# A change to a kernel

A Trainium2 kernel in raw Bass. Each change is traced through the code before it is run; then its result is given, and at the end why.

## The inputs

From the reference program:

~~~python
D_MODEL = 1024
BATCH = 1
SEQ = 256
DEPTH = 1
GRID_W = 64
CTX_LEN = 256
N_HEADS = 6
QK_NOPE_DIM = 128
QK_ROPE_DIM = 64
V_HEAD_DIM = 128
Q_LORA_RANK = 384
KV_LORA_RANK = 256
MLA_WIDTH = N_HEADS * V_HEAD_DIM
FOURIER_GROUPS = 4
FOURIER_GROUP_DIM = 64
FOURIER_WIDTH = FOURIER_GROUPS * FOURIER_GROUP_DIM
MIX_WIDTH = MLA_WIDTH + FOURIER_WIDTH
IN_PROJ_WIDTH = FOURIER_WIDTH + Q_LORA_RANK + KV_LORA_RANK + QK_ROPE_DIM
ROPE_BASE = 10000.0
Q_BLOCK = 128
N_EXPERTS = 32
TOP_K = 4
D_FF = 1024
SWIGLU_LIMIT = 7.0
SWIGLU_ALPHA = 1.702
EXPERT_BLOCK = 128
RMS_EPS = 1e-6
N_MOD = 6
D_A = D_MODEL // 2
GMLP_GROUPS = 4
GMLP_CHUNK = 128
D_B = D_MODEL // 2
CONV_WIDTH = 31
HEAD_DIM = 64
N_HEADS_2 = D_MODEL // 128
D_C = N_HEADS_2 * HEAD_DIM
MOBA_BLOCK = 256
MOBA_TOPK = 3
Q_CHUNK = 128
N_BRANCH = 3
D_BRANCH = 512
W_IN_COLS = 3 * D_A + 3 * D_B + 4 * D_C + N_BRANCH * D_MODEL
ALPHA = (2 * DEPTH) ** 0.25
BETA = (8 * DEPTH) ** -0.25
LN_EPS = 1e-5
DEPTH_3 = 2
N_MOD_3 = 9
def setup_inputs(seed=0):
    out = dict(first_inputs(seed))
    for name, value in second_inputs(seed + 1).items():
        if name != "x":
            out[name + "_2"] = value
    for name, value in third_inputs(seed + 2).items():
        if name != "x":
            out[name + "_3"] = value
    return out
def setup_inputs(seed=0):
    import zlib
    import numpy as np
    out = dict(_drawn_inputs(seed))
    spreads = {}
    factors = {'norm_ffn_post': 2.742,
     'norm_q_lat': 6.343,
     'b_gate': 8.0,
     'b_up': 8.0,
     'b_down': 8.0,
     'mod_b_3': 5.453,
     'norm_g_3': 3.539,
     'pool_scale_3': 6.277,
     'diff_lambda_3': 8.0,
     'diff_subln_g_3': 7.573}
    for name, (base, spread) in spreads.items():
        noise = np.random.default_rng([zlib.crc32(name.encode()), seed]).standard_normal(out[name].shape)
        drawn = base * np.exp(spread * noise) if base else spread * noise
        out[name] = jnp.asarray(drawn.astype(out[name].dtype))
    for name, factor in factors.items():
        out[name] = (out[name] * factor).astype(out[name].dtype)
    return out
~~~

## The kernel

This version passes the check below. Parts that the changes do not touch are left out, as marked.

~~~python
from contextlib import ExitStack, contextmanager
import concourse.bass as bass
import numpy as np
from concourse import mybir
F32 = mybir.dt.float32
F32R = mybir.dt.float32r
I32 = mybir.dt.int32
ALU = mybir.AluOpType
ACT = mybir.ActivationFunctionType
AX = mybir.AxisListType.X
P = 128
D = 1024
SEQ = 256
TT = SEQ // P
# ... lines 15 to 18 left out
H_MLA, NOPE, ROPE, VDIM = 6, 128, 64, 128
# ... lines 20 to 22 left out
E, TOPK, DFF = 32, 4, 1024
# ... lines 24 to 26 left out
ROWS = 4
# ... lines 28 to 32 left out
WINDOWS = (2, 4, 8, 16)
# ... lines 34 to 43 left out
class Signal:
    def __init__(self, nc, name, unit=1):
        self.sem, self.unit = nc.alloc_semaphore(name=name), unit
        self.sent, self.seen, self.turn, self.base = 0, {}, 0, 0
    def up(self):
        self.sent += self.unit
        return self.sem, self.unit
    def own(self, back=0):
        return self.sem, self.turn + (self.sent - back * self.unit)
    def next(self, eng, n=1):
        who = eng.engine
        self.seen[who] = self.seen.get(who, self.base) + n * self.unit
        return self.sem, self.turn + self.seen[who]
# ... lines 57 to 65 left out
        before = [(s.sent, s.seen.get(eng.engine, s.base)) for s, _ in per_turn]
# ... lines 67 to 77 left out
class Core:
    def __init__(self, ctx, nc, ins, out):
        self.nc, self.ins, self.out, self.ctx = nc, ins, out, ctx
# ... lines 81 to 83 left out
        sb = lambda name, shape: ctx.enter_context(nc.sbuf_tensor(name, shape, F32))
        self.stage_signals, self.family_signals = [], {}
        self.x = sb("x", [P, TT, D])
        self.hT = sb("hT", [P, KT, SEQ])
# ... lines 88 to 114 left out
    def column(self, name, at=0, n=1):
        a = self.vec[name] + at
        return self.cols[:, a:a + n]
    def claim(self, pe, b):
        if self.filled[b].sent:
            pe.wait_ge(self.emptied[b].sem, self.filled[b].turn + self.filled[b].sent)
    def read(self, eng, b):
        return self.emptied[b].sem, self.filled[b].turn + self.filled[b].seen[eng.engine]
    def copied(self, pe, *banks):
        for b in banks:
            pe.wait_ge(self.emptied[b].sem, self.filled[b].turn + self.filled[b].sent)
class Stage:
    def __init__(self, core, name, family=None):
        self.core, self.nc, self.name, self.ctx, self.family = core, core.nc, name, ExitStack(), family
# ... lines 129 to 135 left out
    def sb(self, name, shape, dtype=F32):
        return self.ctx.enter_context(self.nc.sbuf_tensor(f"{self.name}_{name}", shape, dtype))
    def sem(self, name, unit=1):
        if self.family is not None and name in self.core.family_signals:
            signal = self.core.family_signals[name]
            signal.base, signal.seen = signal.sent, {}
            return signal
        signal = Signal(self.nc, f"{self.name}_{name}", unit)
        if self.family is not None:
            self.core.family_signals[name] = signal
        self.core.stage_signals.append(signal)
        return signal
# ... lines 148 to 151 left out
class RowTiles:
    def __init__(self, core, st, groups, home):
        self.core, self.tiles = core, []
# ... lines 155 to 160 left out
        for tile, landed, rows, _, group, a in self.tiles:
# ... lines 162 to 169 left out
    def tensor(self, pe, b, first, end):
        at = self.tiles[first][3]
        for tile, landed, rows, column, group, _ in self.tiles[first:end]:
# ... lines 173 to 180 left out
        self.core, self.nc, self.ins = core, core.nc, core.ins
# ... lines 182 to 195 left out
        nc, core = self.nc, self.core
# ... lines 197 to 225 left out
class SideSums:
    def __init__(self, st, w, first, n_pieces, acc, n_turns, slot=None, bias=None):
        self.st, self.rows, self.acc, self.first = st, KT // 2, acc, first
        self.per_turn = n_pieces // n_turns
        self.n_pieces, self.before, self.n_turns = n_pieces, n_pieces % n_turns, n_turns
# ... lines 231 to 241 left out
        self.turn = [(x, self.per_turn) for x in self.loads + self.w_used] + [(self.step, (2 * KT - 2) * self.per_turn)]
    def gpsimd(self, pool, ready=None):
        def load(s, cols):
            self.st.nc.gpsimd.dma_start(self.slot[s][:], self.w[:, s * self.rows:(s + 1) * self.rows, cols])\
                .then_inc(*self.w_in[s].up())
# ... lines 247 to 278 left out
class Norm:
    def __init__(self, st, x, hT, scale=None, shift=None, tag="", normalise=False, xn=None,
                 squared=False):
        self.st, self.x, self.hT, self.scale, self.shift = st, x, hT, scale, shift
        self.normalise, self.squared = normalise or scale is not None, squared
# ... lines 284 to 307 left out
        nc, core = self.st.nc, self.st.core
# ... lines 309 to 342 left out
        nc, core = self.st.nc, self.st.core
# ... lines 344 to 356 left out
    def tensor(self, pe, wait=True):
        nc, core = self.st.nc, self.st.core
# ... lines 359 to 374 left out
class RmsResidual:
    def __init__(self, st, banks, row, y, junk):
        self.st, self.banks, self.row, self.y, self.junk = st, banks, row, y, junk
        self.small = st.sb("post_small", [P, 4, TT])
        self.sq = st.sb("post_sq", [P, TT, 2])
        self.squared, self.total, self.root, self.inv, self.added = [st.sem(f"post_{n}") for n in (
            "squared", "total", "root", "inv", "added")]
    def parts(self):
# ... lines 383 to 385 left out
    def scalar(self, act):
        core, run = self.st.core, self.st.nc.scalar.activation
        core.load_root(act)
        for t, n, b, o in self.parts():
            act.wait_ge(*core.filled[b].next(act))
            run(self.junk[:, t, o], core.bank[b][:], ACT.Square, accum_out=self.sq[:, t, n:n + 1])\
                .then_inc(*self.squared.up())
# ... lines 393 to 397 left out
    def vector(self, dve):
        core, vec, small = self.st.core, self.st.nc.vector, self.small
        for t, n, b, o in self.parts():
            dve.wait_ge(*core.filled[b].next(dve))
            if n == 0:
                dve.wait_ge(*self.squared.next(dve, 2))
# ... lines 404 to 418 left out
def mla(core):
    nc, ins = core.nc, core.ins
    tab = ins["tables"]
    with Stage(core, "mla") as st:
# ... lines 423 to 481 left out
        with Stage(core, "mla_norm") as s0:
# ... lines 483 to 489 left out
            def _(sp):
# ... lines 491 to 495 left out
                for which in range(2):
                    sp.dma_start(brows[which:P:32, :], ins["b_mod"][0:4, :]).then_inc(*brows_in.up())
# ... lines 498 to 563 left out
        with Stage(core, "mla_heads") as s1:
# ... lines 565 to 585 left out
            post = RmsResidual(s1, (3, 4, 5, 6), apost, hidden, ctx_x)
# ... lines 587 to 602 left out
            at = {}
# ... lines 604 to 610 left out
            def free(what):
                return core.emptied[at[what][0]].up()
            def taken(eng, *whats):
                for what in whats:
                    b, n = at[what]
# ... lines 616 to 618 left out
            def _(pe):
                bank = core.bank
                for half in range(2):
                    pe.wait_ge(*w_in_in[half].next(pe))
                    for t in range(TT):
                        for n in range(2):
# ... lines 625 to 627 left out
                            for k in range(4 * half, 4 * half + 4):
                                last = nc.tensor.matmul(bank[b][:, 0:448], core.hT[:, k, t * P:(t + 1) * P],
# ... lines 630 to 646 left out
                for k in range(KT):
                    for s, src in enumerate((core.hT, ctx_hT)):
# ... lines 649 to 723 left out
                def turn(p):
                    taken(pe, ("rope", p))
                    core.claim(pe, 2)
                    fill(nc.tensor.matmul(bank[2][:, SEQ:], table("turn1"), rot[:, 0, :], start=True, stop=True),
                         2, ("turned", p))
# ... lines 729 to 736 left out
                def scores(p):
# ... lines 738 to 741 left out
                    for t in range(TT):
                        mine = slice(t * P, (t + 1) * P)
# ... lines 744 to 747 left out
                        for i in range(2):
                            b, rows = 3 + 2 * i + t, slice(i * ROPE, (i + 1) * ROPE)
# ... lines 750 to 796 left out
                turn(0)
# ... lines 798 to 807 left out
                turn(1)
# ... lines 809 to 814 left out
                turn(2)
# ... lines 816 to 822 left out
                early, late = (0, 1, 2, 3, 6, 7), (4, 5)
                out(0, early)
                values(2)
                out(1, early)
# ... lines 827 to 829 left out
                out(2, early + late)
                out(3, early + late)
# ... lines 832 to 834 left out
            def _(sp):
# ... lines 836 to 853 left out
                sp.dma_start(apost, ins["norm_attn_post"].partition_broadcast(P)).then_inc(*gain_in.up())
# ... lines 855 to 859 left out
                for m in range(2):
                    core.experts_w.load(sp, 0, m)
            @block.vector
            def _(dve):
# ... lines 864 to 892 left out
                for b in (5, 7):
                    src = ready(dve, ("ctx", b))
                    for h in range(2):
                        j = 2 * (b - 4) + h
                        op = vec.tensor_scalar(ctx_hT[:, j, :], src[:, h * SEQ:(h + 1) * SEQ], core.mod1[:, 3, j:j + 1],
                                               core.mod1[:, 2, j:j + 1], ALU.mult, ALU.add)
# ... lines 899 to 986 left out
                vec.tensor_copy(core.mod1[:, 4, :], src[:, 0:KT])
                vec.scalar_tensor_tensor(core.mod1[:, 5, :], src[:, KT:2 * KT], 1.0, pre["norm_ffn_pre"],
# ... lines 989 to 996 left out
                post.vector(dve)
            @block.scalar
            def _(act):
# ... lines 1000 to 1018 left out
                for t in range(TT):
                    src = ready(act, ("px", t, 1))
                    run(px[:, t, 448:], src[:, 0:448], ACT.Copy).then_inc(*free(("px", t, 1)))
                    if t == 0:
                        for b in (4, 6):
                            src = ready(act, ("ctx", b))
                            for h in range(2):
                                j = 2 * (b - 4) + h
                                op = run(ctx_hT[:, j, :], src[:, h * SEQ:(h + 1) * SEQ], ACT.Identity,
                                         scale=core.mod1[:, 3, j:j + 1], bias=core.mod1[:, 2, j:j + 1])
# ... lines 1029 to 1054 left out
                def exponents(p):
                    for i, t in BLOCKS:
                        n = (2 * p + i) * TT + t
                        act.wait_ge(*top.next(act))
                        run(prob[i][:, t, :], core.bank[at["scores", p, i, t][0]][:], ACT.Exp, bias=soft[:, 1, n:n + 1],
# ... lines 1060 to 1084 left out
                take_turned(2)
                for b in (3, 4, 5, 6):
                    core.filled[b].catch_up(act, 1)
                post.scalar(act)
class FirstItem:
    def __init__(self, st):
        self.h_rows = st.sb("h_rows", [P, TT, D])
# ... lines 1092 to 1099 stand in the diff
    return slice(first, first + (P - 1) * ROWS + 1, ROWS)
def route(core, item, gatesT, info, first_slot, expert_of, weights_of, n_items, ends_of, weights):
    nc, ins = core.nc, core.ins
    N = ITEMS + 1
    with Stage(core, "route") as st:
        wr, br = st.sb("wr", [P, KT, E]), st.sb("br", [P, E])
# ... lines 1106 to 1112 stand in the diff
        top8 = st.sb("top8", [P, TT, 8])
        some, need, neg_top, total, inv = [st.sb(n, [P, TT]) for n in ("some", "need", "neg_top", "total", "inv")]
        rounds, ends, past = [st.sb(n, [P, E]) for n in ("rounds", "ends", "past")]
        over_by = st.sb("over_by", [P, E, 4])
        column = st.sb("column", [P, 3])
        diagonal = st.sb("diagonal", [P, 2, N])
        owner = st.sb("owner", [P, N])
        step, topped, exped, gated, masked, chosen, listed = [st.sem(n) for n in (
            "step", "topped", "exped", "gated", "masked", "chosen", "listed")]
        logits_copied, x_copied, xs_done = st.sem("logits_copied"), st.sem("x_copied"), st.sem("xs_done")
        by_expert = lambda a: a.rearrange("p t e -> p e t")
        block = st.block()
        @block.sync
        def _(sp):
            table = lambda name, n: ins["tables"][:, AT[name]:AT[name] + n]
            sp.dma_start(wr[:], ins["w_router"].rearrange("(k p) n -> p k n", p=P)).then_inc(*w_in.up())
            sp.dma_start(br[:], ins["b_router"].partition_broadcast(P)).then_inc(*b_in.up())
# ... lines 1130 to 1140 stand in the diff
            norm.tensor(pe, wait=False)
            pe.wait_ge(*w_in.next(pe))
            core.claim(pe, 4)
            for k in range(KT):
                if k % 2 == 0:
                    core.copied(pe, k // 2)
                last = nc.tensor.matmul(bank[4][0:E, 0:SEQ], wr[:, k, :], core.hT[:, k, :],
# ... lines 1148 to 1150 left out
            pe.wait_ge(*logits_copied.next(pe))
# ... lines 1152 to 1155 left out
            for t in range(TT):
                for n in range(2):
                    b = 2 * t + n
                    core.claim(pe, b)
                    for j in range(4):
                        last = nc.tensor.transpose(bank[b][:, j * P:(j + 1) * P],
                                                   core.hT[:, 4 * n + j, t * P:(t + 1) * P], core.ident[:])
# ... lines 1163 to 1179 left out
            for t in range(TT):
                for n in range(2):
                    last = nc.tensor.matmul(bank[7][n * SLOTS:(n + 1) * SLOTS, :], item.choice[:, t, :],
                                            item.h_rows[:, t, n * 512:(n + 1) * 512], start=t == 0, stop=t == TT - 1)
# ... lines 1184 to 1190 left out
            for j in range(4):
                last = nc.tensor.transpose(bank[7][:, j * P:(j + 1) * P], item.x_rows[:, adjacent(j)], core.ident[:])
# ... lines 1193 to 1196 left out
        def _(act):
            run = nc.scalar.activation
            norm.scalar(act)
            def take(n):
                for b in (2 * n, 2 * n + 1):
                    act.wait_ge(*core.filled[b].next(act))
                    run(item.h_rows[:, n, b % 2 * 512:(b % 2 + 1) * 512], core.bank[b][:], ACT.Copy)\
# ... lines 1204 to 1214 left out
            run(item.x_rows[:], core.bank[7][:], ACT.Copy).then_inc(*core.emptied[7].up())
            act.wait_ge(*core.emptied[7].own())
            act.sem_inc(x_copied.up()[0], 1)
            act.wait_ge(*core.filled[7].next(act))
            run(item.xs[:], core.bank[7][:], ACT.Copy).then_inc(*core.emptied[7].up())
        @block.vector
        def _(dve):
# ... lines 1222 to 1227 left out
            norm.vector(dve)
# ... lines 1229 to 1232 left out
            dve.sem_inc(logits_copied.up()[0], 1)
# ... lines 1234 to 1269 left out
            for t in range(TT):
                op = vec.tensor_scalar(item.choice[:, t, :], item.slot_no[:, 0:SLOTS], info[:, 0, t:t + 1], None,
# ... lines 1272 to 1293 left out
            vec.tensor_scalar(owner[:], core.bank[4][:, 0:N], E - 1.0, None, ALU.min).then_inc(*core.emptied[4].up())
            dve.wait_ge(*core.read(dve, 4))
            vec.tensor_copy(weights_of[:], owner[:]).then_inc(*step.up())
class ExpertWeights:
    def __init__(self, st):
        self.nc, self.ins, self.parts = st.nc, st.core.ins, KT // ROWS
        self.all = st.sb("raw", [P, 3 * self.parts * ROWS * D])
# ... lines 1301 to 1308 stand in the diff
        self.nc.sync.dma_start(to, source.rearrange("o (p k) n -> p (o k) n", p=P)).then_inc(landed, 16)
    def load(self, sp, which, m, free=None):
        for q in range(self.parts):
            p = self.parts * m + q
# ... lines 1313 to 1323 stand in the diff
    PIECES = 3 * PARTS
    raw, landed = weights.raw, weights.landed
# ... lines 1326 to 1332 stand in the diff
        residual_of_y = RmsResidual(st, range(4), post, y, h_rows)
        post_ready = st.sem("post_ready")
        cur = st.sb("cur", [P, 2 * KT + 3 * TT + 2])
        LEAST = E
        items = nc.values_load(n_items[0:1, 0:1], min_val=LEAST, max_val=ITEMS)
        sem = lambda n: st.sem(n).sem
        used = [sem(f"used{i}") for i in range(PIECES)]
        g_copied, u_copied, y_copied = [sem(f"{n}_copied") for n in "guy"]
        g_turned, u_turned = sem("g_turned"), sem("u_turned")
# ... lines 1342 to 1349 left out
        G, U, Y, X = 4, 5, 6, 7
        turned = lambda b: core.bank[b][:].rearrange("p (j h s) -> p j h s", h=2, s=SLOTS)
        tiles = lambda a: a[:].rearrange("p (j h s) -> p j h s", h=2, s=SLOTS)
        def after(eng, semaphore, count):
            if not (isinstance(count, int) and count <= 0):
                eng.wait_ge(semaphore, count)
        def number(eng):
            return eng.value_load(n_items[0:1, 0:1], min_val=LEAST, max_val=ITEMS)
        def expert_at(eng, e):
            at = weights_of[0:1, e:e + 1] if isinstance(e, int) else weights_of[0:1, bass.ds(e, 1)]
            return eng.value_load(at, min_val=0, max_val=E - 1)
        def ended(eng, e):
            at = ends_of[0:1, e:e + 1] if isinstance(e, int) else ends_of[0:1, bass.ds(e, 1)]
# ... lines 1363 to 1404 stand in the diff
                        kt = ROWS * q + k
                        for h in range(2):
                            last = nc.tensor.matmul(bank[b][h * HALF:(h + 1) * HALF, :], stationary(kt),
                                                    raw[p][:, k, h * C:(h + 1) * C], start=kt == 0, stop=kt == KT - 1)
                    last.then_inc(used[p], 1)
            def gate(e, expert, q):
                product(expert, 0, G, lambda kt: tiles(xs)[:, kt % 4, kt // 4, :], [q])
            def up(e, expert):
                after(pe, u_taken, e)
                product(expert, 1, U, lambda kt: tiles(xs)[:, kt % 4, kt // 4, :])
            def down(expert, q):
                product(expert, 2, Y, lambda kt: tiles(act_s)[:, kt % 4, kt // 4, :], [q])
            def turn(count, rows, copied, b, done):
                after(pe, copied, count)
                for j in range(4):
                    last = nc.tensor.transpose(bank[b][:, j * P:(j + 1) * P], rows[:, adjacent(j)], core.ident[:])
                last.then_inc(done, 1)
            def gather(e):
                after(pe, choice_ready, e)
                after(pe, xs_ready, e - 1)
                for t in range(TT):
                    for n in range(2):
                        last = nc.tensor.matmul(bank[X][n * HALF:(n + 1) * HALF, :], choice[:, t, :],
                                                h_rows[:, t, n * C:(n + 1) * C], start=t == 0, stop=t == TT - 1)
# ... lines 1429 to 1435 left out
            def scatter(e, end=False):
                after(pe, spread_ready, e + 1)
                after(pe, y_copied, e + 1)
                for t in range(TT):
                    for h in range(2):
                        rows = slice(h * HALF, (h + 1) * HALF)
                        op = nc.tensor.matmul(bank[2 * t + h][:], spread[rows, t * P:(t + 1) * P], ys[rows, :],
                                              start=False, stop=end)
                        if end:
                            op.then_inc(*core.filled[2 * t + h].up())
            after(pe, xs_ready, 0)
            first = expert_at(pe, 0)
            for q in range(PARTS):
                gate(0, first, q)
            gather(1)
            up(0, first)
            turn(1, g_rows, g_copied, G, g_turned)
            turn(1, x_rows, x_copied, X, x_turned)
            turn(1, u_rows, u_copied, U, u_turned)
            pe.wait_ge(*item.bias_in.next(pe))
            for t in range(TT):
                for h in range(2):
                    core.claim(pe, 2 * t + h)
                    nc.tensor.matmul(bank[2 * t + h][:], gatesT[:, t * P:(t + 1) * P], bd[:, h * C:(h + 1) * C],
                                     start=True, stop=False)
            with pe.Fori(1, items) as e:
                after(pe, xs_ready, e)
                after(pe, g_taken, e)
                expert = expert_at(pe, e)
                for q in range(PARTS):
                    gate(e, expert, q)
# ... lines 1467 to 1471 left out
                turn(e + 1, g_rows, g_copied, G, g_turned)
                spreading(e - 1, Y, y_copied, e)
                up(e, expert)
                turn(e + 1, x_rows, x_copied, X, x_turned)
                turn(e + 1, u_rows, u_copied, U, u_turned)
# ... lines 1477 to 1481 left out
            for q in range(PARTS):
# ... lines 1483 to 1486 left out
        def _(act):
# ... lines 1488 to 1494 left out
            def take_y(e):
                after(act, used[PIECES - 1], e + 1)
                run(ys[:], bank[Y][:], ACT.Copy).then_inc(y_copied, 1)
            def take_g(e):
                after(act, used[PARTS - 1], e + 1)
                run(g_rows[:], bank[G][:], ACT.Copy).then_inc(g_copied, 1)
            def take_u(e):
                take_rows(e + 1)
                after(act, used[2 * PARTS - 1], e + 1)
                run(u_rows[:], bank[U][:], ACT.Copy).then_inc(u_copied, 1)
# ... lines 1505 to 1509 left out
            with act.Fori(1, items) as e:
# ... lines 1511 to 1517 left out
        def _(dve):
            bank, vec = core.bank, nc.vector
            def choose(e, at):
                after(dve, gathered, e - 1)
                for t in range(TT):
                    op = vec.tensor_scalar(choice[:, t, :], slot_no[:, 0:SLOTS], at[:, t:t + 1], None, ALU.is_equal)
# ... lines 1524 to 1527 left out
            bias = lambda name, mine: core.cols[:, bass.ds(mine * KT + core.vec[name], KT)]
            def owner(e, more=0):
                at = slice(e + more, e + more + 1) if isinstance(e, int) else bass.ds(e + more, 1)
                return dve.value_load(expert_of[0:1, at], min_val=0, max_val=E - 1 + more)
# ... lines 1532 to 1535 left out
            def expert(e, first):
# ... lines 1537 to 1542 left out
                vec.tensor_copy(cur[:, RANK:NEXT], row(info[:, bass.ds(mine, 1), :])).then_inc(own, 1)
                vec.tensor_copy(cur[:, NEXT:START], row(info[:, bass.ds(following, 1), 0:TT])).then_inc(own, 1)
                vec.tensor_copy(cur[:, START:], first_slot[:, e:e + 2] if first else first_slot[:, bass.ds(e, 2)])\
# ... lines 1546 to 1558 left out
                after(dve, g_turned, e + 1)
                vec.tensor_tensor(tiles(gate), turned(G), wide(cur[:, 0:KT]), ALU.add).then_inc(g_taken, 1)
# ... lines 1561 to 1572 left out
            expert(0, True)
            with dve.Fori(1, items) as e:
                expert(e, False)
            dve.wait_ge(*item.post_in.next(dve))
            vec.tensor_tensor(post[:], post[:], core.gate1[:, 1, :], ALU.mult).then_inc(*post_ready.up())
# ... lines 1578 to 1580 left out
def experts(core):
    nc, ins = core.nc, core.ins
    with Stage(core, "experts") as st:
        gatesT = st.sb("gatesT", [E, SEQ])
        y = core.hT[:].rearrange("p k n -> p (k n)").rearrange("p (t n) -> p t n", t=TT)
        info = st.sb("info", [P, E + 1, 2 * TT])
        first_slot = st.sb("first_slot", [P, ITEMS + 1])
        expert_of, weights_of = [st.sb(n, [P, ITEMS + 1], I32) for n in ("expert_of", "weights_of")]
        n_items = st.sb("n_items", [P, 1], I32)
        ends_of = st.sb("ends_of", [P, E], I32)
# ... lines 1591 to 1596 stand in the diff
def second(core):
    nc, ins = core.nc, core.ins
    tab = ins["tables"]
    with Stage(core, "second") as st:
        pT = core.big
        A_U, A_V, A_G, B_VAL, B_GLU, B_G, C_Q, C_K, C_V, C_G, MERGE = range(0, 44, 4)
        tiles = lambda a, n=4: pT[:, a:a + n, :]
# ... lines 1604 to 1607 left out
        ring = core.ring
        w_k = [ring[:, s, :].rearrange("p (k n) -> p k n", k=KT) for s in range(2)]
        w_out = [ring[:, s, :].rearrange("p (k n) -> p k n", k=4) for s in range(2)]
# ... lines 1611 to 1629 left out
        mixedT = core.hT
        slot_in = core.slot_in
        consts_in, branch_in, out_in, ln_in = [st.landed(n) for n in ("consts_in", "branch_in", "out_in", "ln_in")]
        norm = Norm(st, core.x, core.hT)
        S = {n: st.sem(n) for n in ("padded", "sig_glu", "conv", "silu_a", "silu_b", "silu_c", "var", "dev",
                                       "av_ready", "step", "z_ready", "neg_top", "exped", "prob_ready",
                                       "centred", "squared", "chan_var", "chan_dev", "scaled", "cv_ready", "yb_ready",
# ... lines 1637 to 1642 left out
        def _(sp):
            sp.dma_start(brow, ins["mod_b_3_row"][2 * D:3 * D].partition_broadcast(P)).then_inc(*brow_in.up())
            sp.dma_start(sg[:], ins["sg_w_2"].rearrange("g t s -> t g s")).then_inc(*consts_in.up())
            for i, name in enumerate(("v_ln_g_2", "v_ln_b_2", "sg_b_2")):
                sp.dma_start(rows[:, i, :], ins[name].partition_broadcast(P)).then_inc(*consts_in.up())
# ... lines 1648 to 1651 left out
            with turns(sp, W2 // 1024 - 1, (slot_in[0], 1), (slot_in[1], 1), (core.filled[1], 1),
                       (core.filled[3], 1)) as i:
                for s in range(2):
                    sp.wait_ge(*core.filled[1 + 2 * s].next(sp))
                    sp.dma_start(w_k[s], w_in[:, :, bass.ds(i * 1024 + (1024 + s * 512), 512)])\
# ... lines 1657 to 1667 left out
            for i, name in enumerate(("ln_g_2", "ln_b_2")):
                sp.dma_start(ln_rows[:, i, :], ins[name].partition_broadcast(P)).then_inc(*ln_in.up())
# ... lines 1670 to 1672 left out
        def _(pe):
            bank = core.bank
            norm.tensor(pe)
            def project(count, between=lambda b: None):
                with turns(pe, count, (slot_in[0], 1), (slot_in[1], 1), *[(core.filled[b], 1) for b in range(4)]):
                    for s in range(2):
                        pe.wait_ge(*slot_in[s].next(pe))
                        for q in range(2):
                            b = 2 * s + q
                            core.claim(pe, b)
                            for f in (2 * q, 2 * q + 1):
                                for k in range(KT):
                                    last = nc.tensor.matmul(bank[b][:, (f % 2) * SEQ:(f % 2 + 1) * SEQ],
                                                            w_k[s][:, k, f * P:(f + 1) * P], core.hT[:, k, :],
# ... lines 1687 to 1756 left out
            pe.wait_ge(*S["squared"].next(pe))
# ... lines 1758 to 1810 left out
        def _(act):
            bank, run = core.bank, nc.scalar.activation
            norm.scalar(act)
            def take(first, count, func):
                with turns(act, count, *[(core.filled[b], 1) for b in range(4)],
                           *[(core.emptied[b], 1) for b in range(4)]) as i:
                    for b in range(4):
                        act.wait_ge(*core.filled[b].next(act))
                        run(pT[:, bass.ds(i * 8 + (first + 2 * b), 2), :],
# ... lines 1820 to 1839 left out
            run(glu[:, :, 0:SEQ], tiles(B_GLU), ACT.Square).then_inc(*S["squared"].up())
# ... lines 1841 to 1860 left out
        def _(dve):
# ... lines 1862 to 1871 left out
            norm.vector(dve)
# ... lines 1873 to 2002 left out
            for t in range(TT):
                for n in range(2):
                    b, o = 2 * t + n, slice(n * 512, (n + 1) * 512)
# ... lines 2006 to 2013 left out
                for n in range(2):
                    o = slice(n * 512, (n + 1) * 512)
# ... lines 2016 to 2019 left out
class FfnWeights:
# ... lines 2021 to 2023 left out
        self.ins = core.ins
# ... lines 2025 to 2030 left out
    def slots(layer, which):
        return (0, 1) if which == 0 else (1, 0)
    def load_gu(self, sp, layer, which, s, at):
        w_gu = self.ins["ffn_w_gu_3"][layer, which].rearrange("(k p) n -> p k n", p=P)
        for m in range(2):
            sp.dma_start(self.wgu[:, s, m], w_gu[:, :, at(m * DFF3)]).then_inc(*self.gu_in[s].up())
    def load_wd(self, sp, layer, which, s, at):
        sp.dma_start(self.wd[:, s], self.ins["ffn_w_down_3"][layer, which][at(0), :]
                     .rearrange("(f p) n -> p f n", p=P)).then_inc(*self.wd_in[s].up())
    def step(self, n):
        return lambda o: slice(o + n * self.F, o + (n + 1) * self.F)
    def first_steps(self, sp, layer, which):
        for n, s in enumerate(self.slots(layer, which)):
            self.load_gu(sp, layer, which, s, self.step(n))
            self.load_wd(sp, layer, which, s, self.step(n))
class Seven:
    ORDER = ("p1", "p2", "p4", "p5", "p6", "p7", "p3")
    HALF = KT // 2
    def __init__(self, st, hT, turned, sums):
        self.st, self.nc, self.hT, self.t, self.s = st, st.nc, hT, turned, sums
        self.t_ready, self.summed, self.p1_ready = [st.sem(n) for n in ("t_ready", "summed", "p1_ready")]
        self.step = st.sem("seven_step")
    def vector_tokens(self, dve):
        core, half = self.st.core, self.HALF
        for b in range(4):
            dve.wait_ge(*core.emptied[b].ahead(1))
        b11, b12 = self.hT[:, 0:half, 0:P], self.hT[:, 0:half, P:]
        b21, b22 = self.hT[:, half:, 0:P], self.hT[:, half:, P:]
# ... lines 2059 to 2076 left out
    def tensor(self, pe, w, first):
        core, half, t, s, hT = self.st.core, self.HALF, self.t, self.s, self.hT
# ... lines 2079 to 2105 left out
        core = self.st.core
# ... lines 2107 to 2110 left out
        core, vec, step = self.st.core, self.nc.vector, self.step
# ... lines 2112 to 2134 left out
def ffn(core, layer, which, scale, shift, gate, beside=None, following=None, early=None, finish=()):
    nc, ins = core.nc, core.ins
    F = FfnWeights.F
    steps = DFF3 // F
    weights = core.ffn_weights
    wgu, wd, gu_in, wd_in = weights.wgu, weights.wd, weights.gu_in, weights.wd_in
    A, B = weights.slots(layer, which)
    with Stage(core, f"ffn{layer}{which}", "ffn") as st:
# ... lines 2143 to 2145 left out
        norm = Norm(st, core.x, core.hT, scale, shift,
                    xn=weights.spare[:, 0:TT * D].rearrange("p (t n) -> p t n", t=TT), squared=True)
# ... lines 2148 to 2163 left out
        def _(pool):
            if pool_row is not None:
                (gate_row, own), = [(g, o) for _, _, g, o in finish if o is not None]
                nc.gpsimd.dma_start(pool_row[:], own.partition_broadcast(P)).then_inc(*pool_row_in.up())
# ... lines 2168 to 2174 left out
        def _(sp):
            if early:
                early(sp)
            def load(s, at, to=(layer, which), down_used=None):
                sp.wait_ge(*core.filled[7].next(sp))
                weights.load_gu(sp, *to, s, at)
                sp.wait_ge(*(down_used or wd_used.next(sp)))
                weights.load_wd(sp, *to, s, at)
# ... lines 2183 to 2191 left out
        def _(pe):
            bank = core.bank
            norm.tensor(pe, wait=False)
            def up(s, first=False):
                pe.wait_ge(*gu_in[s].next(pe, 2))
                seven.tensor(pe, wgu[:, s], first)
# ... lines 2198 to 2258 left out
        def _(act):
# ... lines 2260 to 2276 left out
            for i, (part, _, gate_row, own) in enumerate(finish):
# ... lines 2278 to 2281 left out
                for h in range(2):
# ... lines 2283 to 2285 left out
                    if own is not None:
                        act.wait_ge(*core.read(act, b_of(n)))
                        act.sem_inc(raw_gate.up()[0], 1)
# ... lines 2289 to 2292 left out
        def _(dve):
# ... lines 2294 to 2324 left out
            for part, to, *_ in finish:
# ... lines 2326 to 2329 left out
                vec.tensor_copy(by_half(core.mod3[:, to, 2 * part, :]), columns[:, 0, 0]).then_inc(*step.up())
# ... lines 2331 to 2335 left out
class SevenDown:
    STRASSEN = 9
    BANK = {"p1": 0, "p2": 1, "p3": 2, "p4": 3, "p5": 4, "p6": 5, "p7": 6}
    OUT = (7, 0, 1, 5)
    def __init__(self, st, act, slots, landed, of_act, of_weights, scratch):
        self.st, self.nc, self.act, self.slots, self.landed = st, st.nc, act, slots, landed
        self.s, self.t, self.scratch = of_act, of_weights, scratch
        self.combined, self.used = st.sem("down_combined"), st.sem("down_used")
        self.p1_copied, self.step = st.sem("down_p1_copied"), st.sem("down_step")
        self.steps = act.shape[1]
    def parts(self, n):
# ... lines 2347 to 2349 left out
    def combine(self, dve, n):
# ... lines 2351 to 2356 left out
        if n >= 2:
            dve.wait_ge(*self.used.next(dve))
# ... lines 2359 to 2367 left out
    def tensor(self, pe, n):
        core, bank = self.st.core, self.st.core.bank
# ... lines 2370 to 2372 left out
        for name, left, right in (("p1", a(0, 0), b(0, 0)), ("p2", a(1, 0), b(1, 0)), ("p6", s[1], t[1]),
# ... lines 2374 to 2376 left out
            at = self.BANK[name]
# ... lines 2378 to 2380 left out
            if n == self.STRASSEN - 1:
                last.then_inc(*core.filled[at].up())
        if n < self.STRASSEN - 1:
            last.then_inc(*self.used.up())
    def tensor_rest(self, pe):
        core = self.st.core
# ... lines 2387 to 2389 left out
        for i, at in enumerate(self.OUT):
# ... lines 2391 to 2397 left out
            last.then_inc(*core.filled[at].up())
    def scalar(self, act):
        core = self.st.core
# ... lines 2401 to 2404 left out
        core, vec = self.st.core, self.nc.vector
# ... lines 2406 to 2438 left out
def ffn_late(core, layer, which, scale, shift, gate, early):
    nc, ins = core.nc, core.ins
    F = FfnWeights.F
    steps = DFF3 // F
    weights = core.ffn_weights
    wgu, wd, gu_in = weights.wgu, weights.wd, weights.gu_in
    A, B = weights.slots(layer, which)
    with Stage(core, f"ffn{layer}{which}", "ffn") as st:
# ... lines 2447 to 2449 left out
        ring = core.ring[:].rearrange("p s n -> p (s n)")
        u = ring[:, 4096:4096 + 6 * P].rearrange("p (i m n) -> p i m n", i=3, m=2)
        of_act = ring[:, 4864:4864 + 8 * P].rearrange("p (s i n) -> p s i n", s=2, i=4)
        norm = Norm(st, core.x, core.hT, scale, shift,
                    xn=weights.spare[:, 0:TT * D].rearrange("p (t n) -> p t n", t=TT), squared=True)
# ... lines 2455 to 2469 left out
        def _(sp):
# ... lines 2471 to 2488 left out
            for n in (7, 8, 9):
                sp.wait_ge(*down.used.next(sp))
                load_down(n)
        @block.tensor
        def _(pe):
            norm.tensor(pe, wait=False)
            def up(s, first=False):
                pe.wait_ge(*gu_in[s].next(pe, 2))
                seven.tensor(pe, wgu[:, s], first)
# ... lines 2498 to 2569 left out
def residual(core, dve, gate, junk, added, banks=range(4)):
# ... lines 2571 to 2578 left out
class PoolTables:
    def __init__(self, core, st):
        self.core, self.ins = core, core.ins
        G = len(WINDOWS)
        self.means, self.means_in = st.sb("pool_means", [P, TT, G, SEQ]), st.landed("means_in")
    def load(self, sp):
        G = len(WINDOWS)
        sp.dma_start(self.means[:], self.ins["tables"][:, AT["means"]:AT["means"] + TT * G * SEQ]
                     .rearrange("p (t g n) -> p t g n", t=TT, g=G)).then_inc(*self.means_in.up())
def pool_mixer(core, tables_of_pool, scale, shift, gate):
    nc, ins = core.nc, core.ins
    G = len(WINDOWS)
    with Stage(core, "pool") as st:
# ... lines 2592 to 2595 left out
        norm = Norm(st, core.x, dT, scale, shift, squared=True)
# ... lines 2597 to 2610 left out
        def _(pe):
# ... lines 2612 to 2614 left out
            pe.wait_ge(*norm.normed.next(pe, TT))
# ... lines 2616 to 2654 left out
def diff_attention(core, first_qk, qk_in, scale, shift, gate):
    nc, ins = core.nc, core.ins
    SC = DH3 ** -0.5
    with Stage(core, "diff") as st:
        wv = core.big[:].rearrange("p a b -> p (a b)")[:, 0:8192].rearrange("p (k n) -> p k n", k=KT)
        ring = core.ring[:].rearrange("p s n -> p (s n)")
# ... lines 2661 to 2666 left out
        turn = st.sb("turn", [P, P])
# ... lines 2668 to 2675 left out
        norm = Norm(st, core.x, core.hT, scale, shift, xn=ring[:, 5120:7168].rearrange("p (t n) -> p t n", t=TT),
                    squared=True)
# ... lines 2678 to 2680 left out
        S = {n: st.sem(n) for n in ("turned", "lam_sum", "lam_exp", "neg_top", "prob_ready", "o_taken", "o_sq",
                                       "o_mean", "o_root", "o_ready", "step", "added", "exped")}
# ... lines 2683 to 2689 left out
        def _(sp):
            for i, name in enumerate(("cos3", "sin3")):
                sp.dma_start(cs[:, i, :], ins["tables"][:, AT[name]:AT[name] + SEQ]).then_inc(*small_in.up())
            sp.dma_start(turn[:], ins["tables"][:, AT["turn3"]:AT["turn3"] + P]).then_inc(*small_in.up())
# ... lines 2694 to 2703 left out
        def _(pe):
            bank = core.bank
            norm.tensor(pe, wait=False)
# ... lines 2707 to 2891 left out
        def _(dve):
# ... lines 2893 to 2932 left out
            def take_o(h):
# ... lines 2934 to 2940 left out
                dve.sem_inc(S["o_taken"].up()[0], 1)
# ... lines 2942 to 3015 left out
def third(core):
    w = core.ins["mod_w_3"]
    with Stage(core, "third") as st:
# ... lines 3019 to 3021 left out
        with Stage(core, "pool_tables") as s1:
            tables_of_pool = PoolTables(core, s1)
            with Stage(core, "layer0") as s0:
                sums = s0.sb("sums", [P, 6 * PIECE])
                ffn(core, 0, 0, *part(0, 0), (w[0], 3, 6, sums, b_row(0)), following=(0, 1),
                    early=tables_of_pool.load,
# ... lines 3028 to 3045 left out
        def load_gain(sp):
            sp.dma_start(gain[:], core.ins["final_g_3"].partition_broadcast(P)).then_inc(*gain_in.up())
# ... lines 3048 to 3059 left out
    nc, ins = core.nc, core.ins
    with Stage(core, "first") as st:
        core.mod1, core.gate1 = st.sb("mod1", [P, 6, KT]), st.sb("gate1", [P, 2, D])
        core.cpad = st.sb("cpad", [P, KT, 32])
        core.experts_w = ExpertWeights(st)
# ... lines 3065 to 3068 left out
        core = Core(ctx, nc, ins, out)
# ... lines 3070 to 3079 left out
def tables():
# ... lines 3081 to 3089 left out
    turn = np.zeros((ROPE, ROPE))
# ... lines 3091 to 3105 left out
    first, last = [np.stack([np.clip(n + o * w // 2, 0, SEQ) for w in WINDOWS]) for o in (-1, 1)]
# ... lines 3107 to 3113 left out
    c64, s64, turn = np.ones((DH3, SEQ)), np.zeros((DH3, SEQ)), np.zeros((DH3, DH3))
# ... lines 3115 to 3145 left out
    arrays, ins = {}, {}
# ... lines 3147 to 3163 left out
~~~

## The check

Each version is built for the chip and then run in the instruction-level simulator with its race detector on. The run must end, and the outputs must be finite and agree with the reference within bounds. A version can fail by a data race, a semaphore race, a deadlock, NaN or inf, wrong values, a read of memory that it has not written, or a refusal by the build. The simulator fills memory that was never written with NaN and refuses most reads of bytes that still belong to an earlier tile.

## Change 1, to the kernel above

~~~diff
--- before.py
+++ after.py
@@ -1092,8 +1092,8 @@
         self.choice = st.sb("choice", [P, TT, SLOTS])
         self.x_rows, self.xs = st.sb("x_rows", [P, 512]), st.sb("xs", [P, KT * SLOTS])
         self.slot_no = st.sb("slot_no", [P, 2 * SLOTS])
-        self.bd = st.sb("bd", [E, D])
         self.post = st.sb("post", [P, D])
+        self.bd = self.post[0:E, :]
         self.bias_in, self.post_in = st.landed("bias_in"), st.landed("post_in")
 def adjacent(j):
     first = j // ROWS * ROWS * P + j % ROWS
@@ -1106,7 +1106,8 @@
         upper, row = st.sb("upper", [P, P]), st.sb("row", [P, 5])
         row_no, over = row[:, 0:1], row[:, 1:5]
         w_in, b_in, small_in = st.landed("w_in"), st.landed("b_in"), st.landed("small_in")
-        norm = Norm(st, core.x, core.hT, core.mod1[:, 5, :], core.mod1[:, 4, :], squared=True)
+        norm = Norm(st, core.x, core.hT, core.mod1[:, 5, :], core.mod1[:, 4, :], squared=True,
+                    xn=weights.early[:, 0:TT * D].rearrange("p (t n) -> p t n", t=TT))
         logitT = st.sb("logitT", [E, SEQ])
         logit, above, equal, rank, mask, expo, slot, gates = [st.sb(n, [P, TT, E]) for n in (
             "logit", "above", "equal", "rank", "mask", "expo", "slot", "gates")]
@@ -1130,11 +1131,12 @@
             sp.dma_start(upper[:], table("upper", P)).then_inc(*small_in.up())
             sp.dma_start(item.slot_no[:], table("slot", 2 * SLOTS)).then_inc(*small_in.up())
             sp.dma_start(row[:], table("row", 5)).then_inc(*small_in.up())
-            sp.dma_start(item.bd[:], ins["b_down"]).then_inc(*item.bias_in.up())
+            sp.dma_start(item.bd, ins["b_down"]).then_inc(*item.bias_in.up())
             weights.load(sp, 0, 2)
-            for q in range(weights.parts):
-                weights.stage_gate(sp, 1, q)
-            sp.dma_start(item.post[:], ins["norm_ffn_post"].partition_broadcast(P)).then_inc(*item.post_in.up())
+            for p in range(weights.parts):
+                weights.stage(sp, 1, p)
+            sp.wait_ge(*logits_copied.next(sp))
+            weights.stage(sp, 1, weights.parts)
         @block.tensor
         def _(pe):
             bank = core.bank
@@ -1301,8 +1303,8 @@
         self.raw = [self.all[:, i * ROWS * D:(i + 1) * ROWS * D].rearrange("p (k n) -> p k n", n=D)
                     for i in range(3 * self.parts)]
         self.landed = [st.sem(f"landed{i}").sem for i in range(3 * self.parts)]
-        self.staged = [st.sem(f"gate_staged{q}").sem for q in range(self.parts)]
-        self.home = [st.sem(f"gate_home{q}").sem for q in range(self.parts)]
+        self.staged = [st.sem(f"staged{p}").sem for p in range(self.parts + 1)]
+        self.home = [st.sem(f"home{p}").sem for p in range(self.parts + 1)]
     def load_part(self, sp, which, m, q, to, landed):
         which = which if not isinstance(which, int) else slice(which, which + 1)
         source = self.ins[("w_gate", "w_up", "w_down")[m]][which, ROWS * q * P:ROWS * (q + 1) * P, :]
@@ -1313,11 +1315,13 @@
             if free is not None:
                 free(p)
             self.load_part(sp, which, m, q, self.raw[p][:], self.landed[p])
-    def stage_gate(self, sp, which, q):
-        to = self.ring[:, q, :].rearrange("p (k n) -> p k n", n=D)
-        self.load_part(sp, which, 0, q, to, self.staged[q])
-    def bring_home(self, pool, q):
-        return self.nc.gpsimd.tensor_copy(self.raw[q].rearrange("p k n -> p (k n)"), self.ring[:, q, :])
+    def room(self, p):
+        return self.ring[:, p, :] if p < self.parts else self.early[:]
+    def stage(self, sp, which, p):
+        to = self.room(p).rearrange("p (k n) -> p k n", n=D)
+        self.load_part(sp, which, p // self.parts, p % self.parts, to, self.staged[p])
+    def bring_home(self, pool, p):
+        return self.nc.gpsimd.tensor_copy(self.raw[p].rearrange("p k n -> p (k n)"), self.room(p))
 def experts_tiled(core, item, y, gatesT, info, first_slot, expert_of, weights_of, n_items, ends_of, weights):
     nc, ins = core.nc, core.ins
     PARTS, C, HALF = KT // ROWS, 512, 64
@@ -1326,7 +1330,8 @@
     with Stage(core, "tiled") as st:
         h_rows, choice, x_rows, xs, slot_no, bd, post = (item.h_rows, item.choice, item.x_rows, item.xs, item.slot_no,
                                                           item.bd, item.post)
-        g_rows, u_rows, ys = [st.sb(n, [P, C]) for n in ("g_rows", "u_rows", "ys")]
+        g_rows, ys = [st.sb(n, [P, C]) for n in ("g_rows", "ys")]
+        u_rows = g_rows
         gate, up, sig, act_s = [st.sb(n, [P, KT * SLOTS]) for n in ("gate", "up", "sig", "act_s")]
         gated = st.sb("gated", [P, TT, 2 * SLOTS])
         spread = st.sb("spread", [P, SEQ])
@@ -1363,42 +1368,52 @@
             return eng.value_load(at, min_val=1, max_val=ITEMS)
         @block.sync
         def _(sp):
-            def load(e, m):
+            freed = sem("freed")
+            def at(e):
+                return slice(e, e + 1) if isinstance(e, int) else bass.ds(e, 1)
+            def load(e, last, p):
+                sp.wait_ge(used[p], last)
+                sp.sem_inc(freed, 1)
+                weights.load_part(sp, at(e), p // PARTS, p % PARTS, raw[p][:], landed[p])
+            def stage(e, p):
+                sp.wait_ge(weights.home[p], e)
+                weights.stage(sp, at(e), p)
+            with sp.Fori(1, E - 1) as e:
                 last = ended(sp, e - 1)
-                which = slice(e, e + 1) if isinstance(e, int) else bass.ds(e, 1)
-                weights.load(sp, which, m, lambda p: sp.wait_ge(used[p], last))
-            with sp.Fori(1, E - 1) as e:
-                load(e, 1)
-                for q in range(PARTS):
-                    sp.wait_ge(weights.home[q], e + 1)
-                    weights.stage_gate(sp, bass.ds(e + 1, 1), q)
-                load(e, 2)
-            for m in (1, 2):
-                load(E - 1, m)
-            for q in range(PARTS):
-                sp.wait_ge(weights.home[q], E)
+                load(e, last, PARTS + 1)
+                for p in range(PARTS):
+                    stage(e + 1, p)
+                for p in range(2 * PARTS, PIECES):
+                    load(e, last, p)
+                stage(e + 1, PARTS)
+            sp.dma_start(post[:], ins["norm_ffn_post"].partition_broadcast(P)).then_inc(*item.post_in.up())
+            last = ended(sp, E - 2)
+            for p in range(PARTS + 1, PIECES):
+                load(E - 1, last, p)
+            for p in range(PARTS):
+                sp.wait_ge(weights.home[p], E)
             core.first_w_in_2(sp)
-        room = [sem(f"gate_room{q}") for q in range(PARTS)]
+        room = [sem(f"room{p}") for p in range(PARTS + 1)]
         @block.gpsimd
         def _(pool):
-            for q in range(PARTS):
-                pool.wait_ge(landed[q], 16)
-                pool.sem_inc(weights.home[q], 1)
+            for p in range(PARTS + 1):
+                pool.wait_ge(landed[p], 16)
+                pool.sem_inc(weights.home[p], 1)
             with pool.Fori(1, E) as e:
                 last = ended(pool, e - 1)
-                for q in range(PARTS):
-                    pool.wait_ge(weights.staged[q], 16 * e)
-                    pool.wait_ge(used[q], last)
-                    pool.sem_inc(room[q], 1)
-                    weights.bring_home(pool, q).then_inc(weights.home[q], 1)
+                for p in range(PARTS + 1):
+                    pool.wait_ge(weights.staged[p], 16 * e)
+                    pool.wait_ge(used[p], last)
+                    pool.sem_inc(room[p], 1)
+                    weights.bring_home(pool, p).then_inc(weights.home[p], 1)
         @block.tensor
         def _(pe):
             bank = core.bank
             def product(expert, m, b, stationary, parts=range(PARTS)):
                 for q in parts:
                     p = PARTS * m + q
-                    if m == 0:
-                        pe.wait_ge(weights.home[q], expert + 1)
+                    if p <= PARTS:
+                        pe.wait_ge(weights.home[p], expert + 1)
                     else:
                         pe.wait_ge(landed[p], 16 * expert + 16)
                     for k in range(ROWS):
@@ -1591,6 +1606,7 @@
         weights = core.experts_w
         item = FirstItem(st)
         core.ring = weights.ring = core.hold("ring", [P, 2, 4096])
+        weights.early = st.sb("early", [P, ROWS * D])
         route(core, item, gatesT, info, first_slot, expert_of, weights_of, n_items, ends_of, weights)
         core.slot_in = [Signal(nc, f"slot_in{s}", 16) for s in range(2)]
         experts_tiled(core, item, y, gatesT, info, first_slot, expert_of, weights_of, n_items, ends_of, weights)
~~~

### Trace

1. The hunks, in order.
   - FirstItem: `bd` becomes `self.post[0:E, :]`, so 32 partitions of `post` hold b_down.
   - route, Norm: `xn` becomes 8 KiB of `weights.early`.
   - route, sync: expert 1 is staged in three parts. The third waits for `logits_copied`. The `post` load leaves route.
   - ExpertWeights: `staged` and `home` grow from 2 to 3. `room(p)` is a ring slot, or `early` for p = 2.
   - tiled: `u_rows = g_rows`.
   - tiled, sync: `load`/`stage` are rewritten, a `freed` semaphore is added, and `post` is loaded after the loop.
   - tiled, gpsimd and tensor: parts 0..2 go through `home`.
   - experts: `early` [P, 4096] is allocated, 16 KiB per partition.

2. Constants: KT = 8, ROWS = 4, PARTS = 2, PIECES = 6. Pieces 0,1 are gate, 2,3 are up, 4,5 are down. `p // parts, p % parts` gives (0,0), (0,1), (1,0), so the third staged part is up's first half, which matches `raw[2]`.

3. Does `home` count right? Pool waits `landed[p] >= 16` for p = 0,1,2 and increments `home[p]` to 1. `bring_home` for e = 1 makes it 2, and for e = 31 it makes it 32. PE asks for `expert + 1`: 1 for expert 0, 17 for expert 16, 32 for expert 31. `landed[2]` receives only the first 16, and PE no longer waits on it for p = 2 because the test is `p <= PARTS`. Counts agree.

4. Can staging overwrite a room not yet brought home? `stage(e + 1, p)` waits `home[p] >= e + 1`, which is reached once expert e is copied out. At e = 1 it waits for 2, and at e = 30 for 31. Pool for e waits `staged[p] >= 16 * e`. Route supplies 16, iteration 1 supplies 32, and iteration 30 supplies 496 = 16 * 31. One DMA is in flight per semaphore at a time, since the next waits for the copy that waited for the full count. That closes it.

5. Pieces 3, 4 and 5: iterations 1..30 load all three, and after the loop `range(PARTS + 1, PIECES)` loads 3, 4, 5 for expert 31. `landed[3]` reaches 16 * 32. Each load waits `used[p] >= last`.

6. Could this order deadlock? SP in iteration e waits `used[3]`, then `home[0]`, `home[1]`, then `used[4]`, `used[5]`, then `home[2]`. Pool needs `used[2] >= last`, from up of the last item of expert e-1, and `staged[2] >= 16e`, sent at the end of SP iteration e-1. That staging follows down loads that need only items of expert e-2. Nothing there waits on expert e's own up. No cycle shows.

7. `early` in route: the normalised rows are read by the transposes in `norm.tensor`. PE then issues the logit matmuls, DVE copies them and does `dve.sem_inc(logits_copied...)`. SP waits for that before staging. PE matmuls complete in program order, so the transposes are finished. The later transposes of h read `core.hT`. `next(sp)` keeps its own count, so the wait is for 1. The two lines before the increment on DVE are left out.

8. `bd` inside `post`: PE waits `bias_in`, reads `bd` before its loop, and down(0) comes later in PE's order. SP loads `post` only after iteration 30, which waited on `used[4]` and `used[5]` for items past the first. The Trainium skill's TensorE page has matmuls completing in program order, so those reads are over. DVE waits `post_in` before reading. bd starts at partition 0, as gatesT does, so the operand stays legal.

9. `freed` is only incremented, by SP in order, and nobody waits on it: no semaphore race.

10. Space in tiled is +16 -4 -2 = +10 KiB, and in route +16 -8 -4 = +4 KiB. Raw is 96 KiB, ring 32, early 16, and x, hT, h_rows, gate1 8 each. Small tensors bring a rough sum near 205 KiB. The full list is left out, so the total cannot be formed. The GpSimd copy from `early` to `raw[2]` is SBUF to SBUF, which is legal.

11. `u_rows = g_rows`, in the loop. PE order is gate(e), turn g, up(e), turn x, turn u. `take_u` writes after `used[3] >= e + 1`, signalled by up(e), which follows turn g in PE's order. `take_g(e + 1)` writes after `used[1] >= e + 2`, signalled by gate(e+1), which follows turn u. Both directions are ordered in iterations 1, a middle one and the last.

12. The same pair before the loop. PE issues gate(0), gather(1), `up(0, first)`, and only then `turn(1, g_rows, g_copied, G, g_turned)`. Here up(0) precedes the turn. `take_g(0)` writes `g_rows` on `used[1] >= 1` and raises `g_copied` to 1. `take_u(0)` calls `take_rows(1)`, which belongs to the x copy that PE turns later, then waits `used[3] >= 1` and writes the same 2 KiB. `used[3]` becomes 1 when up(0) ends, before the four transposes that read the gate rows.

13. What would order that write after the read? `turn` waits only for `g_copied >= 1`, already true. `take_u` has no wait on `g_turned`. A wait on ScalarE between `take_g(0)` and `take_u(0)` for something derived from `g_turned` (the sigmoid of the gate, say) would close it. The lines of ScalarE's prologue are left out. With separate buffers no such wait was needed, and the diff adds none there. On the printed lines, ScalarE overwrites `g_rows` while PE transposes it.

14. Weighing: staging, `early`, `bd` and `post` all close. An open access is the first item's up copy into `g_rows` against the gate transposes, unordered by any printed line. A race report in the first item is the most likely failure. A pass remains possible if ScalarE's hidden order places the gate's sigmoid before `take_u(0)`. The space sum is a smaller risk. Forecast: a data race.

Verdict before the run: it fails with a data race (chance of passing: 40 in 100).

### Result

The version failed with a data race.

~~~text
RaceCondition: Single-core race (core 0)
WRITE(tiled_g_rows) without proper synchronization with prior op READ(tiled_g_rows) which is PE instruction #523, but this WRITE is only synchronized with PE instructions through #522.
Prior Instruction I-1718 :  PE Matmult wait:S[tiled_g_copied]>=1 out=[dt.float32@bank4_set:[[512, 128], [1, 128]]] in=[dt.float32@ident_set:[[128, 128], [1, 128]], dt.float32@tiled_g_rows_set:[[512, 128], [4, 128]]] start_tensor_calc=True stop_tensor_calc=True is_transpose=True tile_size=(128, 128) tile_position=(0, 0) 
Current Instruction I-1973 : ACT Activation wait:S[tiled_used3]>=1 out=[dt.float32@tiled_g_rows_set:[[512, 128], [1, 512]]] in=[dt.float32@bank5_set:[[512, 128], [1, 512]], 0, 1, 0] func=ActivationFunctionType.Copy  update:S[tiled_u_copied]++1
~~~

## Trying a fix

Steps 12 and 13 found it: PE #523 is the first transpose of `g_rows`, I-1973 is `take_u(0)`, and `tiled_used3 >= 1` covers PE only through #522, up(0)'s end. The repair takes the loop's order: turn the gate rows before `up(0, first)`.

~~~diff
--- before.py
+++ after.py
@@ -1464,6 +1464,6 @@
                 gate(0, first, q)
             gather(1)
+            turn(1, g_rows, g_copied, G, g_turned)
             up(0, first)
-            turn(1, g_rows, g_copied, G, g_turned)
             turn(1, x_rows, x_copied, X, x_turned)
             turn(1, u_rows, u_copied, U, u_turned)
~~~

`used[3]` is now raised after the four gate transposes in PE order, so `take_u(0)` writes `g_rows` after they have read it. No count or space changes. PE now waits for `g_copied` before up(0); `take_g(0)` needs only gate(0), and gather(1) still precedes, so a deadlock is unlikely unless ScalarE's left-out prologue asks for up first. A later fault in the staging or in `post` could have been hidden, but the printed counts close. Chance of passing: 88 in 100.

The patched version passed the check.

The pass confirms that turning the gate rows before `up(0, first)` closes the reported pair, and shows no second fault in the simulator; the patched version was not run on a chip. It cures the fault: the second writer's release now follows the reads. Every line of the change stays. Given up is the freedom of up(0) to run while ScalarE copies the gate rows. The printed loop already turns them before `up(e, expert)`, so it needs no mending.

## Why change 1 failed

The deciding rule is that a completion increment covers its own and earlier PE work, and no later PE work. It comes from the code with the Trainium skill (TensorE: Matmul & The Clock Gate), which has matmuls start and complete in program order. The separate `u_rows` made the prologue's order harmless.

A chip is exposed too: the skill's architecture page calls unsynchronised access by independent engines a real hazard. Whether timing hides it is not run.

The trace in hindsight. Steps 12 and 13 decided it. The counts hold on recount: `home` 1, 17 and 32, `staged` 16, 32 and 496, `landed[3]` 16 * 32, space +10 and +4 KiB.

Step 13 left open whether ScalarE's left-out prologue holds a closing wait; the message settles that it does not. Step 10 rested on an incomplete list; the kernel was built and simulated, so it fits. Steps 7 and 8 lean partly on left-out DVE and PE loop lines. The patched version keeps `early`, the staging and the shared `bd`/`post` and passes, so those doubts close in the simulator.

To carry over. When two buffers are merged into one, check the prologue separately from the loop: where the reader and the second writer are different engines, as here, some wait must hold the second writer until the last read of the first contents is complete. Where the reader is TensorE, whose matmuls complete in program order, the completion increment of that last read or of any later matmul will do; that of an earlier one will not.
